# A change to a kernel

A Trainium2 kernel in raw Bass. Each change is traced through the code before it is run; then its result is given, and at the end why.

## The inputs

From the reference program:

~~~python
D_MODEL = 1024
BATCH = 1
SEQ = 256
DEPTH = 2
GRID_W = 64
CTX_LEN = 256
D_MIX = D_MODEL
CONF_W = D_MIX // 4
SCONV_W = D_MIX // 4
LRU_W = D_MIX // 2
MIX_HEAD_DIM = 64
MIX_HEADS = D_MIX // MIX_HEAD_DIM
CONF_K = 31
SCONV_K = 3
LRU_CONV_K = 4
CONF_PAD = ((CONF_K - 1) // 2, (CONF_K - 1) // 2)
SCONV_PAD = ((SCONV_K - 1) // 2, (SCONV_K - 1) // 2)
LRU_PAD = (LRU_CONV_K // 2, LRU_CONV_K - 1 - LRU_CONV_K // 2)
LRU_HEAD_DIM = 64
LRU_HEADS = LRU_W // LRU_HEAD_DIM
LRU_C = 8.0
D_FF = ((8 * D_MODEL // 3 + 127) // 128) * 128
N_EXPERTS = 8
TOP_K = 2
N_DENSE = (DEPTH + 1) // 2
N_MOE = DEPTH // 2
EPS = 1e-6
SPLITS = (CONF_W, 2 * CONF_W, 2 * CONF_W + SCONV_W, 2 * CONF_W + 2 * SCONV_W,
          2 * CONF_W + 3 * SCONV_W, 2 * CONF_W + 3 * SCONV_W + LRU_W)
W_IN_COLS = 2 * CONF_W + 3 * SCONV_W + 2 * LRU_W
C_X_START = SPLITS[4]
C_X_END = SPLITS[5]
kernel_name = 'hybrid_conformer_shortconv_rglru_moe_dit'
~~~

The reference program's inputs, by name, type and shape:

~~~text
x: float32 [1, 256, 1024]
c: float32 [1, 1024]
ctx: float32 [1, 256, 1024]
c_ctx: float32 [1024]
w_mod: float32 [2, 1024, 6144]
b_mod: float32 [2, 6144]
g_norm1: float32 [2, 1024]
g_norm2: float32 [2, 1024]
w_in: float32 [2, 1024, 2304]
conf_w: float32 [2, 31, 256]
conf_b: float32 [2, 256]
conf_ln_g: float32 [2, 256]
conf_ln_b: float32 [2, 256]
sconv_w: float32 [2, 3, 256]
lru_conv_w: float32 [2, 4, 512]
lru_conv_b: float32 [2, 512]
lru_wa: float32 [2, 2, 8, 64, 64]
lru_ba: float32 [2, 2, 512]
lru_wx: float32 [2, 2, 8, 64, 64]
lru_bx: float32 [2, 2, 512]
lru_lam: float32 [2, 2, 512]
g_mix: float32 [2, 1024]
w_out: float32 [2, 1024, 1024]
ffn_w1: float32 [1, 1024, 2816]
ffn_w3: float32 [1, 1024, 2816]
ffn_w2: float32 [1, 2816, 1024]
router_w: float32 [1, 1024, 8]
router_b: float32 [1, 8]
moe_w1: float32 [1, 8, 1024, 2816]
moe_w3: float32 [1, 8, 1024, 2816]
moe_w2: float32 [1, 8, 2816, 1024]
g_final: float32 [1024]
~~~

## The kernel

This version passes the check below. Parts that the changes do not touch are left out, as marked.

~~~python
import concourse.bass as bass
from concourse import mybir
from contextlib import ExitStack
F32 = mybir.dt.float32
F32R = mybir.dt.float32r
I32 = mybir.dt.int32
U32 = mybir.dt.uint32
ALU = mybir.AluOpType
ACT = mybir.ActivationFunctionType
AXX = mybir.AxisListType.X
P = 128
D = 1024
KD = D // P
NC = 256
NX = 256
T = NC + NX
GRID = 64
ROWS = NX // GRID
DFF = 2816
KF = DFF // P
KG = KF // 2
# ... lines 22 to 28 stand in the diff
CONF_PAD = CONF_K // 2
CW = 2048
RAW = 5
SPL = 3
WIN_ORDER = [0, 1, 4, 3, 2, 5, 6, 7, 8]
NWIN, NWOUT = 9, 4
UP, DOWN = 2 * KF // 2, KF // 2
PER_EXPERT = UP + DOWN
# ... lines 37 to 39 left out
E_SLOT = [s for n in (5, 5, 4, 5, 5, 4, 5) for s in range(n)]
assert len(E_SLOT) == PER_EXPERT and max(E_SLOT) < RAW
GATHER = UP + 4
UPC = [(m, 2 * q, 2, 1024 * g, 1024) for g in range(2) for m in range(2) for q in range(4)]
# ... lines 44 to 46 left out
W1_FIRST, W3_FIRST = (0, 8, 16), (4, 12, 19)
# ... lines 48 to 50 left out
SEL_AT, PICK_AT = 5, UP
# ... lines 52 to 59 left out
def parts_at(where, j):
    return [p for p in where if where[p] == j]
# ... lines 62 to 81 left out
]):
    _t, _rows = table(_parts)
    for _name, _row, _k in _t:
# ... lines 85 to 90 stand in the diff
    def __call__(self, *name):
        self.n += 1
        if name and not self.again:
            assert name not in self.marks
            self.marks[name] = self.n
        return 1
SPLIT = [("w_in", 0, c) for c in WIN_ORDER] + [("w_out", 0, c) for c in range(NWOUT)]
# ... lines 98 to 109 left out
def schedule():
    chunks = [("x", 0), ("x", 1)] + [("mod", 0, j) for j in range(NORM1)] + SPLIT[:SPL]
# ... lines 112 to 116 left out
POS = {c: n for n, c in enumerate(CHUNKS)}
def width(c):
    return KG * P if c[0] == "down" else CW
def program(nc, a, out, known, marks):
    def at(*name):
        return known[name] if known else 1
    ctx = ExitStack()
    with ctx:
        def sem(name):
            return ctx.enter_context(nc.semaphore(name))
        cursor = [-(-nc.sbuf_base // 64) * 64]
        def sb(name, shape, dt=F32):
            size = 4
            for s in shape[1:]:
                size *= s
            t = nc.alloc_sbuf_tensor_at(name, shape, dt, offset=cursor[0])
            cursor[0] += -(-size // 32) * 32
            return t
        ident = sb("ident", [P, P])
        ones_d = sb("ones_d", [P, P])
        ones_h = sb("ones_h", [P, KD, HEADS])
        eps = sb("eps", [P, 1])
# ... lines 139 to 148 left out
        raw = sb("raw", [P, RAW, CW])
# ... lines 150 to 155 left out
        rs = sb("rs", [P, T])
# ... lines 157 to 165 left out
        sp_ = sb("sp_", [P, 2, NC + 2 + NX + 2 * GRID])
        y = sb("y", [P, KD, T])
        assert cursor[0] <= nc.sbuf_usable_end, cursor[0]
        cursor[0] = area
# ... lines 170 to 173 left out
        cursor[0] = rest
        rows_sb = sb("rows_sb", [P, 4, P])
        cursor[0] = rest
        f_hi = sb("f_hi", [P, KG, T], F32R)
        f_lo = sb("f_lo", [P, KG, T], F32R)
        cursor[0] = area
        hT = sb("hT", [P, KD, NX])
        ht_hi = sb("ht_hi", [P, 2, D], F32R)
        ht_lo = sb("ht_lo", [P, 2, D], F32R)
        sel = sb("sel", [P, 2, CAP], F32R)
        selT = sb("selT", [P, NX], F32R)
        hc_hi = sb("hc_hi", [P, KD, CAP], F32R)
# ... lines 186 to 191 stand in the diff
        y_lo = sb("y_lo", [P, D], F32R)
        rw = sb("rw", [P, KD, NE])
        rb = sb("rb", [1, NE])
# ... lines 195 to 202 left out
        comb = sb("comb", [P, 2, TURNS])
        pos = sb("pos", [P, 2, TURNS])
        pos1 = sb("pos1", [P, 2, 1])
        cw1 = sb("cw1", [P, 2, 1])
        warm = sb("warm", [P, 1])
        slot_w = sb("slot_w", [P, 1])
        full = sb("full", [P, NE])
        rev = sb("rev", [P, NE])
        again = sb("again", [P, 2, 8])
        again_i = sb("again_i", [P, 2, 8], I32)
        key = sb("key", [P, NE])
        skey = sb("skey", [P, NE])
        thr = sb("thr", [P, NE])
# ... lines 216 to 223 stand in the diff
        assert cursor[0] <= nc.sbuf_usable_end, cursor[0]
        cursor[0] = gates_at
        one = sb("one", [1, P])
        before = sb("before", [P, P])
        all1 = sb("all1", [P, P])
        iota_s = sb("iota_s", [P, CAP])
# ... lines 230 to 232 left out
        hidx = sb("hidx", [P, 256])
        gsx = sb("gsx", [P, 256])
        y_x = sb("y_x", [P, 256])
# ... lines 236 to 241 stand in the diff
        fo = sb("fo", [P, 2, D])
        bank = [ctx.enter_context(nc.psum_tensor(f"bank{i}", [P, 512], F32)) for i in range(8)]
        MOD, STAT = bank[6], bank[7]
        pe_done, act_done, dve_done, pool_done = sem("pe_done"), sem("act_done"), sem("dve_done"), sem("pool_done")
        table_in, gate_in, rout_in, stored = sem("table_in"), sem("gate_in"), sem("rout_in"), sem("stored")
        raw_in = [sem(f"raw_in{s}") for s in range(RAW)]
# ... lines 248 to 253 stand in the diff
            arrived[c] = level[n % RAW]
        e_arrived, e_level = [], [0] * RAW
        for j in range(PER_EXPERT):
            e_level[E_SLOT[j]] += 16
            e_arrived.append(e_level[E_SLOT[j]])
# ... lines 259 to 289 left out
                w = a["ffn_w2"][0].rearrange("(k p) c -> p k c", p=P)
                return w[:, KG * l:KG * l + KG, P * c[2]:P * c[2] + P]
            return (a["ctx"] if l == 0 else a["x"])[0].rearrange("(t p) c -> p t c", p=P)
# ... lines 293 to 300 stand in the diff
            return STAT[:, 0:256] if j % 2 else MOD[:, 256:512]
        def evacuated(c):
# ... lines 303 to 318 left out
        def _(sp):
            def load(c):
                n = POS[c]
                slot = raw[:, n % RAW, :]
                if n >= RAW:
                    sp.wait_ge(free_sem(CHUNKS[n - RAW]), at(*free_name(CHUNKS[n - RAW])))
                if c[0] == "up":
                    dst = slot.rearrange("p (k w c) -> p k w c", k=KD, w=2)
                    f = P * (KG * c[1] + c[2])
                    for w, name in enumerate(("ffn_w1", "ffn_w3")):
                        src = a[name][0].rearrange("(k p) c -> p k c", p=P)[:, :, f:f + P]
# ... lines 330 to 334 left out
            def gate_weights(l):
                for w, name in enumerate(("lru_wa", "lru_wx")):
                    for d in range(2):
                        src = a[name][l, d].rearrange("(t u) i j -> u i t j", u=2)
                        for u in range(2):
                            half = slice(64 * u, 64 * u + 64)
                            sp.dma_start(G[half, 8 * d + 4 * w:8 * d + 4 * w + 4, half], src[u])\
                              .then_inc(gate_in, 16)
            for n, (parts, _, _) in enumerate(TABLES):
                for name, row, rows in parts:
                    src = a[name]
# ... lines 346 to 351 left out
            sp.wait_ge(pool_done, at("G_zero"))
            gate_weights(0)
            for c in CHUNKS[2 + NORM1:]:
                if c == ("up", 0, 5):
# ... lines 356 to 374 stand in the diff
                before = max([i for i in range(j) if E_SLOT[i] == E_SLOT[j]], default=None)
                if before is None:
                    sp.wait_ge(dve_done, at("e_lo", last[E_SLOT[j]]) - K + shift)
                elif before < SPL:
                    sp.wait_ge(dve_done, at("next_lo", before) - K + shift)
                else:
                    sp.wait_ge(dve_done, at("e_lo", before) + shift)
                if top:
                    sp.wait_ge(x_pe, at("x_mm", last[E_SLOT[j]] if before is None else before))
# ... lines 384 to 390 stand in the diff
                sp.wait_ge(free_sem(c), at(*free_name(c)))
            sp.wait_ge(pe_done, at("mm", ORD[("w_out", 1, NWOUT - 1)]))
            sp.dma_start(rw[:, :, :], a["router_w"][0].rearrange("(k p) e -> p k e", p=P)).then_inc(rout_in, 16)
            sp.dma_start(rb[:, :], a["router_b"]).then_inc(rout_in, 16)
# ... lines 395 to 423 stand in the diff
        @block.gpsimd
        def _(pool):
            def own():
                if pool_n.n:
                    pool.wait_ge(pool_done, pool_n.n)
            for m, v in ((ident, 0.0), (ones_d, 1.0 / D), (eps, EPS)):
                own()
                nc.gpsimd.memset(m[:, :], v).then_inc(pool_done, pool_n())
            own()
            nc.gpsimd.affine_select(out=ident[:, :], in_=ident[:, :], compare_op=ALU.not_equal, fill=1.0, base=0,
                                    pattern=[[-1, P]], channel_multiplier=1).then_inc(pool_done, pool_n("ident"))
# ... lines 435 to 478 left out
            nc.gpsimd.iota(iota_e[:, :], pattern=[[1, NE]], base=0, channel_multiplier=0,
                           allow_small_or_imprecise_dtypes=True).then_inc(pool_done, pool_n())
            own()
            nc.gpsimd.affine_select(out=before[:, :], in_=before[:, :], compare_op=ALU.is_gt, fill=0.0, base=0,
                                    pattern=[[1, P]], channel_multiplier=-1).then_inc(pool_done, pool_n("routing"))
            own()
            nc.gpsimd.memset(thr[:, :], 8.0 * (CAP + 1) - 0.5).then_inc(pool_done, pool_n())
            own()
            nc.gpsimd.memset(cap[:, :], float(CAP)).then_inc(pool_done, pool_n())
            own()
# ... lines 489 to 494 stand in the diff
                own()
                nc.gpsimd.memset(gm[XCAP * g:XCAP * g + XCAP, g:g + 1], 1.0).then_inc(pool_done, pool_n())
                own()
                nc.gpsimd.iota(iota_x[:, XCAP * g:XCAP * g + XCAP], pattern=[[1, XCAP]], base=CAP, channel_multiplier=0,
                               allow_small_or_imprecise_dtypes=True)\
                    .then_inc(pool_done, pool_n(*(("caps",) if g == XGROUP - 1 else ())))
            for nothing in (y_hi, y_lo, selT):
                own()
                nc.gpsimd.memset(nothing[:, :].bitcast(F32), 0.0).then_inc(pool_done, pool_n(*(("no_y",) if nothing is selT else ())))
        @block.tensor
        def _(pe):
            def mm(dst, lhsT, rhs, first, last):
                return nc.tensor.matmul(dst, lhsT, rhs, start=first, stop=last)
# ... lines 508 to 537 left out
            def modulation(l, j):
                c = ("mod", l, j)
                slot = POS[c] % RAW
# ... lines 541 to 688 left out
            def back(d0, done, count, name, top=False):
                for d in range(d0, d0 + 4):
                    dst = bank[BACK[d // 2]][:, 256 * (d % 2):256 * (d % 2) + 256]
                    mm(dst, y_hi[:, P * d:P * d + P], selT[:, :], True, False)
                    i = mm(dst, y_lo[:, P * d:P * d + P], selT[:, :], False, not top)
                    if top:
                        i = mm(dst, y_x[:, P * (d % 2):P * (d % 2) + P], selTx[:, d // 2, :], False, True)
                i.then_inc(done, count(name, d0 // 4))
            def x_mm(j):
                slot = raw[:, E_SLOT[j], :]
                pe.wait_ge(exp_in[E_SLOT[j]], e_arrived[j])
                if j < UP:
                    m, k0, nk, c0, nc_ = UPC[j]
                    bw = 256 if nc_ == 1024 else P
                    col = P if nc_ == 256 else 0
# ... lines 704 to 712 left out
                else:
                    for kk in range(2):
                        k = 2 * (j - UP) + kk
                        u, place = x_place(k)
# ... lines 717 to 722 left out
            def x_turn(n, b):
# ... lines 724 to 726 left out
                for t in range(2):
                    i = nc.tensor.transpose(bank[b][:, P * t:P * t + P], hidx[:, P * t:P * t + P], ident[:, :])
                i.then_inc(x_pe, xpe_n("x_turn", n))
            def x_sel():
                for t in range(2):
                    mm(bank[7][:, 256:257], sel_x[:, t, :].bitcast(F32), cw1[:, t, :], t == 0, t == 1)
# ... lines 733 to 738 stand in the diff
                    for n, (src, t) in enumerate([(ht_hi, 0), (ht_hi, 1), (ht_lo, 0), (ht_lo, 1)]):
                        i = mm(bank[Y_X][:, XCAP * k:XCAP * k + XCAP], src[:, t, P * k:P * k + P],
                               sel_x[:, t, 0:XCAP], n == 0, n == 3)
                i.then_inc(x_pe, xpe_n("x_gather"))
            def expert(turn_no, top=False, top_back=False):
                de, ae = turn_no * Kd, turn_no * Ka
                def turn(p):
# ... lines 746 to 759 left out
                def up(j):
                    m, k0, nk, c0, nc_ = UPC[j]
# ... lines 762 to 805 left out
                for j in range(UP, PER_EXPERT):
# ... lines 807 to 830 left out
                    if j == GATHER + 1:
                        gather("next_gather", 1)
            pe.wait_ge(dve_done, at("first_sel"))
# ... lines 834 to 841 stand in the diff
            expert(0, top=True)
            marks[("per_expert", "pe")] = pe_n.n - n0
# ... lines 844 to 861 stand in the diff
            i.then_inc(fin_pe, fpe_n("fin_ms"))
            for t in range(2):
                for d in range(KD):
                    pe.wait_ge(fin_dve, at("fin_y", d))
                    i = nc.tensor.transpose(bank[2 * t + d // 4][:, P * (d % 4):P * (d % 4) + P],
                                            fy[:, d, P * t:P * t + P], ident[:, :])
                i.then_inc(fin_pe, fpe_n("fin_turn", t))
        @block.scalar
        def _(act):
# ... lines 871 to 890 left out
            def h_high(l, w, which, dst, name):
                for d in range(KD):
                    act.wait_ge(dve_done, at("t", l, w, d))
                    for s in which:
                        shift = modT[:, l, 8 * (0 if w == 1 else 3) + d, s:s + 1]
# ... lines 896 to 1061 left out
            def expert(turn_no, top=False):
                pp, de = turn_no * Kp, turn_no * Kd
                act.wait_ge(act_done, at("table") - Ka + turn_no * Ka)
                nc.scalar.activation(warm[:, :], eps[:, :], ACT.Silu).then_inc(act_done, act_n("table"))
                def hd_high(p):
                    n = part_cols(p) // P
                    act.wait_ge(pe_done, at("e_turn", p) + pp)
                    nc.scalar.activation(hd_hi[:, 4 * p:4 * p + n, :],
                                         bank[6 + p % 2][:, 0:n * P].rearrange("p (k c) -> p k c", c=CAP), ACT.Copy)\
                        .then_inc(act_done, act_n("e_hd_hi", p))
                for j in range(PER_EXPERT):
                    n = j + SPL
                    act.wait_ge(pe_done, at("e_mm", j) + pp)
                    if j == PER_EXPERT - 1:
                        act.wait_ge(dve_done, at("e_slot_w") + de)
                        for half in range(2):
                            nc.scalar.activation(y_hi[:, 512 * half:512 * half + 512], bank[4 + half][:, :], ACT.Copy,
                                                 scale=slot_w[:, :]).then_inc(act_done, act_n("e_y_hi", half))
                    if n < PER_EXPERT:
                        e_hi(n, pp, turn_no * e_level[E_SLOT[n]], "e_hi")
                    else:
                        n -= PER_EXPERT
                        e_hi(n, pp, (turn_no + 1) * e_level[E_SLOT[n]], "next_hi")
                    if j == SEL_AT:
                        act.wait_ge(pe_done, at("e_turned") + pp)
                        nc.scalar.activation(selT[:, :], bank[6][:, 0:NX], ACT.Copy)\
                            .then_inc(act_done, act_n("e_selT"))
                    for p in parts_at(TURN_AT, j - 1):
                        hd_high(p)
                    for p in parts_at(SILU_AT, j):
                        if p >= 2:
                            act.wait_ge(dve_done, at("e_hid", p - 2) + de)
                        nc.scalar.activation(gs[:, p % 2, 0:part_cols(p)], bank[p % 2][:, 0:part_cols(p)], ACT.Silu)\
                            .then_inc(act_done, act_n("e_silu", p))
                    if top:
                        x_step(j)
                    if j in (GATHER + 1, GATHER + 2):
                        gathered(pp, "next_gather", j - GATHER - 1, "next_hc")
            for j in range(SPL):
                e_hi(j, 0, 0, "first_hi")
            for part in range(2):
                gathered(0, "first_gather", part, "first_hc")
            n0 = act_n.n
# ... lines 1105 to 1119 stand in the diff
            for t in range(2):
                act.wait_ge(fin_pe, at("fin_turn", t))
                nc.scalar.activation(fo[:, t, 0:512], bank[2 * t][:, :], ACT.Copy)\
                    .then_inc(fin_act, fact_n("fin_o", t))
        @block.vector
        def _(dve):
            V = nc.vector
            def own(back=0):
                dve.wait_ge(dve_done, dve_n.n - back)
# ... lines 1129 to 1139 left out
            def normed(l, w, which, low_part):
# ... lines 1141 to 1149 left out
                def lo_of(d):
                    dve.wait_ge(act_done, at("h_hi", l, w, d))
                    for s in which:
                        shift = modT[:, l, 8 * (0 if w == 1 else 3) + d, s:s + 1]
# ... lines 1154 to 1449 left out
            V.tensor_scalar(pos[:, :, 0:NE], pos[:, :, 0:NE], -1.0, None, ALU.add).then_inc(dve_done, dve_n())
            V.tensor_scalar(rev[:, :], iota_e[:, :], -1.0, float(NE), ALU.mult, ALU.add).then_inc(dve_done, dve_n())
            own()
            V.scalar_tensor_tensor(key[:, :], MOD[:, RANK + 2 * NE:RANK + 3 * NE], float(NE), rev[:, :],
                                   ALU.mult, ALU.add).then_inc(dve_done, dve_n())
            own()
            V.max(skey[:, :], key[:, :]).then_inc(dve_done, dve_n())
            own()
            V.max_index(order_u[:, :], skey[:, :], key[:, :]).then_inc(dve_done, dve_n())
# ... lines 1459 to 1466 stand in the diff
                    dve.wait_ge(act_done, at("ht_hi", t, half))
                    V.tensor_tensor(ht_lo[:, t, cols], bank[2 * t + half][:, :], ht_hi[:, t, cols].bitcast(F32),
                                    ALU.subtract).then_inc(dve_done, dve_n())
            Kp, Ka, Kd = (at("per_expert", x) for x in ("pe", "act", "dve"))
            def pick(turn, name, shift):
                dve.wait_ge(dve_done, dve_n.n + shift)
                c = dve.value_load(col_i[0:1, bass.ds(turn, 1)], min_val=0, max_val=TURNS - 1)
                column = bass.ds(c, 1)
                V.tensor_copy(pos1[:, :, :], pos[:, :, column]).then_inc(dve_done, dve_n())
                V.tensor_copy(cw1[:, :, :], comb[:, :, column]).then_inc(dve_done, dve_n())
                dve.wait_ge(dve_done, dve_n.n + shift)
                for t in range(2):
                    V.tensor_scalar(sel[:, t, :], iota_s[:, :], pos1[:, t, :], None, ALU.is_equal)\
                        .then_inc(dve_done, dve_n(*((name,) if t else ())))
            def e_low(j, shift, high, name):
# ... lines 1482 to 1491 stand in the diff
                if j == SEL_AT + 1:
                    dve.wait_ge(x_pe, at("x_turned"))
                    V.tensor_copy(slot_wx[:, :], bank[7][:, 256:257]).then_inc(x_dve, xdve_n("x_slot_w"))
                    for g in range(XGROUP):
                        V.tensor_scalar(selTx[:, g, :], bank[7][:, 0:NX], gm[:, g:g + 1], None, ALU.mult)\
                            .then_inc(x_dve, xdve_n(*(("x_selT",) if g == XGROUP - 1 else ())))
                for n in parts_at(X_HID_AT, j):
# ... lines 1499 to 1504 left out
            def expert(turn_no, top=False):
# ... lines 1506 to 1513 left out
                for j in range(PER_EXPERT):
# ... lines 1515 to 1540 left out
                    for p in parts_at(TURN_AT, j - 2):
                        hd_low(p)
                    if n < PER_EXPERT:
                        e_low(n, ae, "e_hi", "e_lo")
                    else:
                        e_low(n - PER_EXPERT, ae, "next_hi", "next_lo")
                    if j == PICK_AT:
# ... lines 1548 to 1611 stand in the diff
            dve.wait_ge(fin_act, at("fin_sd"))
            V.reciprocal(rs[:, 0:NX], rs[:, 0:NX]).then_inc(fin_dve, fdve_n())
            dve.wait_ge(fin_dve, fdve_n.n)
            for d in range(KD):
                V.scalar_tensor_tensor(fy[:, d, :], xT[:, d, NC:T], colv("g_final", d), rs[:, 0:NX],
                                       ALU.mult, ALU.mult).then_inc(fin_dve, fdve_n("fin_y", d))
            for t in range(2):
                dve.wait_ge(fin_act, at("fin_o", t))
                V.tensor_copy(fo[:, t, 512:D], bank[2 * t + 1][:, :])\
                    .then_inc(fin_dve, fdve_n(*(("fin_out",) if t else ())))
# ... lines 1622 to 1625 left out
def build(nc, shapes, known):
    aps = {n: nc.dram_tensor(f"in_{n}", shape, F32, kind="ExternalInput").ap() for n, shape in shapes.items()}
    out = nc.dram_tensor("out_0", (1, NX, D), F32, kind="ExternalOutput").ap()
    marks = {}
    program(nc, aps, out, known, marks)
    return marks
def kernel(**inputs):
# ... lines 1633 to 1637 left out
    marks = build(bacc.Bacc("TRN2", target_bir_lowering=False, num_devices=1), shapes, None)
# ... lines 1639 to 1642 left out
~~~

## The check

Each version is built for the chip and then run in the instruction-level simulator with its race detector on. The run must end, and the outputs must be finite and agree with the reference within bounds. A version can fail by a data race, a semaphore race, a deadlock, NaN or inf, wrong values, a read of memory that it has not written, or a refusal by the build. The simulator fills memory that was never written with NaN and refuses most reads of bytes that still belong to an earlier tile. The race detector takes semaphore waits and drains, with what follows from them, as order. Queue order serves between TensorE's matmuls and transposes, except in the row-tile case below; on another engine it does not order a compute instruction's write after an earlier compute instruction's read, whatever the distance. It also counts as data races, when nothing orders them, two engines on one PSUM bank and 32-partition quadrant, reads included; two matmuls from different row tiles of one tiling mode into one bank and quadrant; and two Pool instructions in which different Q7 cores both read or both write the same 16 partitions, the cores being counted from each operand's start partition. A wait on an engine's compute instruction covers its earlier compute instructions. Most reads of SBUF or PSUM bytes last written under another tensor's name are refused, padding included.

## Change 1, to the kernel above

~~~diff
--- before.py
+++ after.py
@@ -22,7 +22,13 @@
 NE = 8
 CAP = 128
 MORE = 3
+NT = 4
+NS = NE - NT
 TURNS = NE + MORE + 1
+SCAP = 64
+S_SILU_AT = {0: 3, 1: 11, 2: 18}
+S_HID_AT = {0: 7, 1: 15, 2: 21}
+S_TURN_AT = {0: 8, 1: 16, 2: 22}
 HEADS = D // 64
 EPS = 1e-6
 CONF_K, SCONV_K, LRU_K = 31, 3, 4
@@ -85,6 +91,10 @@
         COL[_name] = COLS + _row
     TABLES.append((_t, _rows, COLS))
     COLS += _rows
+def s_place(kt):
+    if kt < 16:
+        return 4 * (kt // 8) + kt % 4, kt % 8 // 4
+    return (8 + kt % 2, (kt - 16) // 2) if kt < 20 else (10, kt - 20)
 class Count:
     def __init__(self, marks):
         self.n, self.marks, self.again = 0, marks, False
@@ -186,6 +196,7 @@
         hc_lo = sb("hc_lo", [P, KD, CAP], F32R)
         gs = sb("gs", [P, 2, 512])
         hid = sb("hid", [P, 2, 512])
+        hds = nc.alloc_sbuf_tensor_at("hds", [P, KF // 2, P], F32, offset=cursor[0])
         hd_hi = sb("hd_hi", [P, KF, CAP], F32R)
         hd_lo = sb("hd_lo", [P, KF, CAP], F32R)
         y_hi = sb("y_hi", [P, D], F32R)
@@ -216,8 +227,15 @@
         cap = sb("cap", [P, NE])
         order_u = sb("order_u", [P, NE], U32)
         order_f = sb("order_f", [P, TURNS])
-        order_i = sb("order_i", [P, TURNS], I32)
-        col_i = sb("col_i", [P, TURNS], I32)
+        order_t = sb("order_t", [P, TURNS])
+        order_i = sb("order_i", [P, TURNS + 1], I32)
+        col_i = sb("col_i", [P, TURNS + 1], I32)
+        extra = sb("extra", [P, 8])
+        extra_i = sb("extra_i", [P, 1], I32)
+        pos1_s = sb("pos1_s", [P, 2, 1])
+        cw1_s = sb("cw1_s", [P, 2, 1])
+        slot_ws = sb("slot_ws", [P, 1])
+        gm_s = sb("gm_s", [P, 2])
         slot_wx = sb("slot_wx", [P, 1])
         gm = sb("gm", [P, XGROUP])
         selTx = sb("selTx", [P, XGROUP, NX])
@@ -236,6 +254,9 @@
         assert cursor[0] <= gates_at + 16 * P * 4, cursor[0]
         cursor[0] = area
         hdx = sb("hdx", [P, 6, P])
+        hcs = sb("hcs", [P, KD, SCAP])
+        y_s = sb("y_s", [P, 512])
+        sel_s = sb("sel_s", [P, 2, P], F32R)
         cursor[0] = area
         fq = sb("fq", [P, KD, NX])
         fy = sb("fy", [P, KD, NX])
@@ -248,6 +269,8 @@
         exp_in = [sem(f"exp_in{s}") for s in range(RAW)]
         fin_dve, fin_act, fin_pe = sem("fin_dve"), sem("fin_act"), sem("fin_pe")
         x_dve, x_act, x_pe = sem("x_dve"), sem("x_act"), sem("x_pe")
+        s_dve, s_act, s_pe = sem("s_dve"), sem("s_act"), sem("s_pe")
+        s_in = [sem(f"s_in{s}") for s in range(RAW)]
         arrived, level = {}, [0] * RAW
         for n, c in enumerate(CHUNKS):
             level[n % RAW] += 32 if c[0] == "up" else 16
@@ -293,8 +316,9 @@
         pe_n, act_n, dve_n, pool_n = (Count(marks) for _ in range(4))
         fpe_n, fact_n, fdve_n = (Count(marks) for _ in range(3))
         xpe_n, xact_n, xdve_n = (Count(marks) for _ in range(3))
+        spe_n, sact_n, sdve_n = (Count(marks) for _ in range(3))
         LOGIT, RANK = 256, 288
-        BACK = (2, 3, 6, 7)
+        BACK, BACK_S = (2, 3, 6, 7), (1, 3, 5, 7)
         def mod_rows(l, j):
             if l == 0 and j < NORM1:
                 return bank[j % 6][:, 0:256]
@@ -356,19 +380,19 @@
                     sp.wait_ge(pe_done, at("gate", 0, 7))
                     gate_weights(1)
                 load(c)
-            def expert_chunk(e, j):
+            def expert_chunk(e, j, landed):
                 slot = raw[:, E_SLOT[j], :]
                 if j < UP:
                     m, k0, nk, c0, nc_ = UPC[j]
                     src = a[("moe_w1", "moe_w3")[m]][0].rearrange("e (k p) c -> (e k) p c", p=P)
                     src = src[bass.ds(e * KD + k0, nk), :, c0:c0 + nc_]
                     sp.dma_start(slot.rearrange("p (k c) -> p k c", k=nk), src.rearrange("k p c -> p k c"))\
-                      .then_inc(exp_in[E_SLOT[j]], 16)
+                      .then_inc(landed[E_SLOT[j]], 16)
                 else:
                     src = a["moe_w2"][0].rearrange("e (k p) c -> (e k) p c", p=P)
                     src = src[bass.ds(e * KF + 2 * (j - UP), 2), :, :]
                     sp.dma_start(slot.rearrange("p (k c) -> p k c", k=2), src.rearrange("k p c -> p k c"))\
-                      .then_inc(exp_in[E_SLOT[j]], 16)
+                      .then_inc(landed[E_SLOT[j]], 16)
             K = at("per_expert", "dve")
             last = {E_SLOT[j]: j for j in range(PER_EXPERT)}
             def slot_free(j, shift, top):
@@ -384,7 +408,7 @@
             def chunks(e, j0, j1, shift, top=False):
                 for j in range(j0, j1):
                     slot_free(j, shift, top)
-                    expert_chunk(e, j)
+                    expert_chunk(e, j, exp_in)
             def expert_of(turn):
                 return sp.value_load(order_i[0:1, bass.ds(turn, 1)], min_val=0, max_val=NE - 1)
             for c in CHUNKS[-RAW:]:
@@ -395,29 +419,50 @@
             sp.wait_ge(dve_done, at("order"))
             e = expert_of(0)
             for j in range(RAW):
-                expert_chunk(e, j)
+                expert_chunk(e, j, exp_in)
             sp.wait_ge(dve_done, at("first_lo", SPL - 1))
             chunks(e, RAW, PER_EXPERT, 0, True)
             e = expert_of(1)
             chunks(e, 0, RAW, K, True)
-            with sp.Fori(1, NE - 1, 1) as turn:
+            with sp.Fori(1, NT - 1, 1) as turn:
                 e = expert_of(turn)
                 chunks(e, RAW, PER_EXPERT, turn * K)
                 e = expert_of(turn + 1)
                 chunks(e, 0, RAW, (turn + 1) * K)
-            e = expert_of(NE - 1)
-            chunks(e, RAW, PER_EXPERT, (NE - 1) * K)
+            e = expert_of(NT - 1)
+            chunks(e, RAW, PER_EXPERT, (NT - 1) * K)
             sp.wait_ge(dve_done, at("again"))
-            e = expert_of(NE)
-            chunks(e, 0, SPL, NE * K)
+            e = expert_of(NT)
+            chunks(e, 0, SPL, NT * K)
             with sp.Fori(0, MORE, 1) as r:
-                e = expert_of(NE + r)
-                after = expert_of(NE + 1 + r)
+                e = expert_of(NT + r)
+                after = expert_of(NT + 1 + r)
                 left = sp.value_load(again_i[0:1, 0, bass.ds(r, 1)], min_val=0, max_val=NE)
                 with sp.If(left > 0):
-                    chunks(e, SPL, PER_EXPERT, (NE + r) * K)
-                    chunks(after, 0, SPL, (NE + 1 + r) * K)
+                    chunks(e, SPL, PER_EXPERT, (NT + r) * K)
+                    chunks(after, 0, SPL, (NT + 1 + r) * K)
                 sp.nop()
+            done = (NT - 1 + sp.value_load(extra_i[0:1, 0:1], min_val=0, max_val=MORE)) * K
+            Ks = at("per_s", "pe")
+            def s_chunks(e, j0, j1, shift, first=False):
+                for j in range(j0, j1):
+                    before = max([i for i in range(j) if E_SLOT[i] == E_SLOT[j]], default=None)
+                    if before is not None:
+                        sp.wait_ge(s_pe, at("s_mm", before) + shift)
+                    elif first:
+                        sp.wait_ge(dve_done, (at("next_lo", j) if j < SPL else at("e_lo", last[E_SLOT[j]])) + done)
+                    else:
+                        sp.wait_ge(s_pe, at("s_mm", last[E_SLOT[j]]) - Ks + shift)
+                    expert_chunk(e, j, s_in)
+            e = expert_of(NE)
+            s_chunks(e, 0, RAW, 0, True)
+            with sp.Fori(0, NS - 1, 1) as turn:
+                e = expert_of(turn + NE)
+                s_chunks(e, RAW, PER_EXPERT, turn * Ks)
+                e = expert_of(turn + NE + 1)
+                s_chunks(e, 0, RAW, (turn + 1) * Ks)
+            e = expert_of(TURNS - 1)
+            s_chunks(e, RAW, PER_EXPERT, (NS - 1) * Ks)
             sp.wait_ge(fin_dve, at("fin_out"))
             sp.dma_start(out[0].rearrange("(t p) c -> p t c", p=P), fo[:, :, :]).then_inc(stored, 16)
             sp.wait_ge(stored, 16)
@@ -489,6 +534,20 @@
             nc.gpsimd.memset(gm[:, :], 0.0).then_inc(pool_done, pool_n())
             own()
             nc.gpsimd.memset(thr[:, 0:1], 8.0 * (CAP + XCAP + 1) - 0.5).then_inc(pool_done, pool_n())
+            own()
+            nc.gpsimd.memset(thr[:, NT:NE], 8.0 * (SCAP + 1) - 0.5).then_inc(pool_done, pool_n())
+            own()
+            nc.gpsimd.memset(cap[:, NT:NE], float(SCAP)).then_inc(pool_done, pool_n())
+            own()
+            nc.gpsimd.memset(gm_s[:, :], 0.0).then_inc(pool_done, pool_n())
+            for g in range(2):
+                own()
+                nc.gpsimd.memset(gm_s[SCAP * g:SCAP * g + SCAP, g:g + 1], 1.0).then_inc(pool_done, pool_n())
+            own()
+            nc.gpsimd.memset(order_i[:, TURNS:TURNS + 1], 0).then_inc(pool_done, pool_n())
+            own()
+            nc.gpsimd.memset(col_i[:, TURNS:TURNS + 1], 0).then_inc(pool_done, pool_n())
+            own()
             own()
             nc.gpsimd.memset(cap[:, 0:1], float(CAP + XCAP)).then_inc(pool_done, pool_n())
             for g in range(XGROUP):
@@ -733,6 +792,79 @@
                 for t in range(2):
                     i = nc.tensor.transpose(bank[7][:, P * t:P * t + P], sel_x[:, t, :].bitcast(F32), ident[:, :])
                 i.then_inc(x_pe, xpe_n("x_turned"))
+            def s_gather(b, name):
+                for k in range(KD):
+                    for n, (src, t) in enumerate([(ht_hi, 0), (ht_hi, 1), (ht_lo, 0), (ht_lo, 1)]):
+                        i = mm(bank[b][:, SCAP * k:SCAP * k + SCAP], src[:, t, P * k:P * k + P],
+                               sel_s[:, t, 0:SCAP], n == 0, n == 3)
+                i.then_inc(s_pe, spe_n(name))
+            def s_back(d0, done, count, name):
+                for d in range(d0, d0 + 4):
+                    i = mm(bank[BACK_S[d // 2]][:, 256 * (d % 2):256 * (d % 2) + 256],
+                           y_s[:, P * (d % 4):P * (d % 4) + P], selTx[:, d // 4, :], True, True)
+                i.then_inc(done, count(name, d0 // 4))
+            def s_expert(n, first=False):
+                Kd, Ka = at("per_s", "dve"), at("per_s", "act")
+                sd, sa = n * Kd, n * Ka
+                def turned(g):
+                    pe.wait_ge(s_dve, at("s_hid", g) + sd)
+                    if g:
+                        pe.wait_ge(s_act, at("s_hd", g - 1) + sa)
+                    for t in range(4 if g < 2 else 3):
+                        i = nc.tensor.transpose(bank[6][:, P * t:P * t + P], hid[:, 0, P * t:P * t + P], ident[:, :])
+                    i.then_inc(s_pe, spe_n("s_turn", g))
+                if first:
+                    pe.wait_ge(act_done, at("next_hc") + more_a)
+                else:
+                    pe.wait_ge(s_dve, at("s_hc") - Kd + sd)
+                for j in range(PER_EXPERT):
+                    slot = raw[:, E_SLOT[j], :]
+                    if j in W1_FIRST[1:]:
+                        pe.wait_ge(s_act, at("s_silu", W1_FIRST.index(j) - 1) + sa)
+                    if j in W3_FIRST[1:]:
+                        pe.wait_ge(s_dve, at("s_hid", W3_FIRST.index(j) - 1) + sd)
+                    if j == W3_FIRST[0] and first:
+                        pe.wait_ge(s_dve, at("s_add", 3))
+                    pe.wait_ge(s_in[E_SLOT[j]], e_arrived[j] + n * e_level[E_SLOT[j]])
+                    if j < UP:
+                        m, k0, nk, c0, nc_ = UPC[j]
+                        bw, col = nc_ // 2, 256 if nc_ == 256 else 0
+                        for kk in range(nk):
+                            for g in range(2):
+                                o = nc_ * kk + bw * g
+                                i = mm(bank[2 * m][SCAP * g:SCAP * g + SCAP, col:col + bw], hcs[:, k0 + kk, :],
+                                       slot[:, o:o + bw], k0 + kk == 0, k0 + kk == KD - 1)
+                    else:
+                        for kk in range(2):
+                            k = 2 * (j - UP) + kk
+                            u, place = s_place(k)
+                            pe.wait_ge(s_act, at("s_hd", k // 8) + sa)
+                            for g in range(2):
+                                o = D * kk + 512 * g
+                                i = mm(bank[4][SCAP * g:SCAP * g + SCAP, :], hds[:, u, SCAP * place:SCAP * place + SCAP],
+                                       slot[:, o:o + 512], k == 0, k == KF - 1)
+                    i.then_inc(s_pe, spe_n("s_mm", j))
+                    if j == 0 and first:
+                        for half in range(2):
+                            pe.wait_ge(dve_done, at("e_y", half) + more_d)
+                            back(4 * half, s_pe, spe_n, "s_back")
+                    elif j == 0:
+                        pe.wait_ge(s_act, at("s_y") - Ka + sa)
+                        pe.wait_ge(s_dve, at("s_selT") - Kd + sd)
+                        for half in range(2):
+                            s_back(4 * half, s_pe, spe_n, "s_back")
+                    if j == SEL_AT:
+                        pe.wait_ge(s_dve, at("s_add", KD - 1) + sd)
+                        for t in range(2):
+                            mm(bank[5][:, 256:257], sel_s[:, t, :].bitcast(F32), cw1_s[:, t, :], t == 0, t == 1)
+                        for t in range(2):
+                            i = nc.tensor.transpose(bank[5][:, P * t:P * t + P], sel_s[:, t, :].bitcast(F32), ident[:, :])
+                        i.then_inc(s_pe, spe_n("s_turned"))
+                    for g in parts_at(S_TURN_AT, j):
+                        turned(g)
+                    if j == GATHER:
+                        pe.wait_ge(s_dve, at("s_sel") + sd)
+                        s_gather(7, "s_gather")
             def x_gather():
                 pe.wait_ge(x_dve, at("x_sel"))
                 for k in range(KD):
@@ -834,8 +966,11 @@
             for part in range(2):
                 gather("first_gather", part)
             x_gather()
+            pe.wait_ge(s_dve, at("s_first_sel"))
+            s_gather(3, "s_first_gather")
             pe.wait_ge(act_done, at("first_hc"))
             pe.wait_ge(x_dve, at("x_hc"))
+            pe.wait_ge(s_dve, at("s_first_hc"))
             pe.wait_ge(dve_done, at("first_lo", SPL - 1))
             pe.wait_ge(pool_done, at("no_y"))
             n0 = pe_n.n
@@ -844,18 +979,27 @@
             pe_n.n, pe_n.again = n0, True
             expert(1, top_back=True)
             pe_n.n = n0
-            with pe.Fori(2, NE, 1) as e:
+            with pe.Fori(2, NT, 1) as e:
                 expert(e)
             pe_n.n = n0
             pe.wait_ge(dve_done, at("again"))
             with pe.Fori(0, MORE, 1) as r:
                 left = pe.value_load(again_i[0:1, 0, bass.ds(r, 1)], min_val=0, max_val=NE)
                 with pe.If(left > 0):
-                    expert(r + NE)
+                    expert(r + NT)
                 pe.nop()
-            pe.wait_ge(fin_dve, at("last_y"))
+            done = NT - 1 + pe.value_load(extra_i[0:1, 0:1], min_val=0, max_val=MORE)
+            more_d, more_a = done * Kd, done * Ka
+            n0 = spe_n.n
+            s_expert(0, first=True)
+            marks[("per_s", "pe")] = spe_n.n - n0
+            spe_n.n, spe_n.again = n0, True
+            with pe.Fori(1, NS, 1) as n:
+                s_expert(n)
+            pe.wait_ge(s_act, at("s_y") + (NS - 1) * at("per_s", "act"))
+            pe.wait_ge(s_dve, at("s_hc") + (NS - 1) * at("per_s", "dve"))
             for half in range(2):
-                back(4 * half, fin_pe, fpe_n, "last_back")
+                s_back(4 * half, fin_pe, fpe_n, "last_back")
             for d in range(KD):
                 pe.wait_ge(fin_dve, at("fin_sq", d))
                 i = mm(bank[5][:, 0:NX], ones_d[:, :], fq[:, d, :], d == 0, d == KD - 1)
@@ -1105,15 +1249,39 @@
             expert(0, top=True)
             marks[("per_expert", "act")] = act_n.n - n0
             act_n.n, act_n.again = n0, True
-            with act.Fori(1, NE, 1) as e:
+            with act.Fori(1, NT, 1) as e:
                 expert(e)
             act_n.n = n0
             act.wait_ge(dve_done, at("again"))
             with act.Fori(0, MORE, 1) as r:
                 left = act.value_load(again_i[0:1, 0, bass.ds(r, 1)], min_val=0, max_val=NE)
                 with act.If(left > 0):
-                    expert(r + NE)
+                    expert(r + NT)
                 act.nop()
+            def s_expert(n):
+                sp_, sd = n * at("per_s", "pe"), n * at("per_s", "dve")
+                for j in range(PER_EXPERT):
+                    for g in parts_at(S_SILU_AT, j):
+                        w = 512 if g < 2 else 384
+                        act.wait_ge(s_pe, at("s_mm", j) + sp_)
+                        if g:
+                            act.wait_ge(s_dve, at("s_hid", g - 1) + sd)
+                        nc.scalar.activation(gs[:, 0, 0:w], bank[0][:, 0:w], ACT.Silu).then_inc(s_act, sact_n("s_silu", g))
+                    for g in parts_at(S_TURN_AT, j):
+                        u = 4 if g < 2 else 3
+                        act.wait_ge(s_pe, at("s_turn", g) + sp_)
+                        nc.scalar.activation(hds[:, 4 * g:4 * g + u, :],
+                                             bank[6][:, 0:u * P].rearrange("p (u c) -> p u c", c=P), ACT.Copy)\
+                            .then_inc(s_act, sact_n("s_hd", g))
+                act.wait_ge(s_pe, at("s_mm", PER_EXPERT - 1) + sp_)
+                act.wait_ge(s_dve, at("s_slot_w") + sd)
+                nc.scalar.activation(y_s[:, :], bank[4][:, :], ACT.Copy, scale=slot_ws[:, :]).then_inc(s_act, sact_n("s_y"))
+            n0 = sact_n.n
+            s_expert(0)
+            marks[("per_s", "act")] = sact_n.n - n0
+            sact_n.n, sact_n.again = n0, True
+            with act.Fori(1, NS, 1) as n:
+                s_expert(n)
             act.wait_ge(fin_pe, at("fin_ms"))
             nc.scalar.activation(rs[:, 0:NX], bank[5][:, 0:NX], ACT.Sqrt, bias=eps[:, :])\
                 .then_inc(fin_act, fact_n("fin_sd"))
@@ -1459,8 +1627,11 @@
             own()
             V.tensor_copy(order_f[:, 0:NE], order_u[:, :]).then_inc(dve_done, dve_n())
             own()
-            V.tensor_copy(order_i[:, 0:NE], order_f[:, 0:NE]).then_inc(dve_done, dve_n("order"))
-            V.tensor_copy(col_i[:, 0:NE], order_f[:, 0:NE]).then_inc(dve_done, dve_n())
+            dve.wait_ge(pool_done, at("caps"))
+            V.tensor_copy(order_i[:, 0:NT], order_f[:, 0:NT]).then_inc(dve_done, dve_n("order"))
+            V.tensor_copy(order_i[:, NE:TURNS], order_f[:, NT:NE]).then_inc(dve_done, dve_n())
+            V.tensor_copy(col_i[:, 0:NT], order_f[:, 0:NT]).then_inc(dve_done, dve_n())
+            V.tensor_copy(col_i[:, NE:TURNS], order_f[:, NT:NE]).then_inc(dve_done, dve_n())
             for t in range(2):
                 for half in range(2):
                     cols = slice(512 * half, 512 * half + 512)
@@ -1482,10 +1653,10 @@
                 dve.wait_ge(act_done, at(high, j) + shift)
                 V.tensor_tensor(w_lo[:, j % SPL, :], raw[:, E_SLOT[j], :], w_hi[:, j % SPL, :].bitcast(F32),
                                 ALU.subtract).then_inc(dve_done, dve_n(name, j))
-            def add_back(d, done, level, count, name):
+            def add_back(d, done, level, count, name, banks=BACK):
                 dve.wait_ge(done, level)
                 V.scalar_tensor_tensor(xT[:, d, NC:T],
-                                       bank[BACK[d // 2]][:, 256 * (d % 2):256 * (d % 2) + 256],
+                                       bank[banks[d // 2]][:, 256 * (d % 2):256 * (d % 2) + 256],
                                        modT[:, 1, 40 + d, 1:2], xT[:, d, NC:T], ALU.mult, ALU.add)\
                     .then_inc(*count(name, d))
             def x_step(j):
@@ -1548,64 +1719,111 @@
                         pick(turn_no + 1, "next_sel", de)
                 dve.wait_ge(dve_done, dve_n.n + de)
                 V.memset(slot_w[:, :], 0.0).then_inc(dve_done, dve_n("e_end"))
+            def s_pick(turn, shift, name):
+                c = dve.value_load(col_i[0:1, bass.ds(turn, 1)], min_val=0, max_val=TURNS - 1)
+                column = bass.ds(c, 1)
+                V.tensor_copy(pos1_s[:, :, :], pos[:, :, column]).then_inc(s_dve, sdve_n())
+                V.tensor_copy(cw1_s[:, :, :], comb[:, :, column]).then_inc(s_dve, sdve_n())
+                dve.wait_ge(s_dve, sdve_n.n + shift)
+                for t in range(2):
+                    for g in range(2):
+                        V.tensor_scalar(sel_s[:, t, SCAP * g:SCAP * g + SCAP], iota_s[:, 0:SCAP], pos1_s[:, t, :], None,
+                                        ALU.is_equal).then_inc(s_dve, sdve_n(*((name,) if t and g else ())))
             pick(0, "first_sel", 0)
-            dve.wait_ge(pool_done, at("caps"))
             for t in range(2):
                 V.tensor_scalar(sel_x[:, t, :], iota_x[:, :], pos1[:, t, :], None, ALU.is_equal)\
                     .then_inc(x_dve, xdve_n(*(("x_sel",) if t else ())))
-            V.tensor_tensor(key[:, :], skey[:, :], thr[:, :], ALU.subtract).then_inc(dve_done, dve_n())
-            own()
-            V.scalar_tensor_tensor(full[:, :], key[:, :], 0.0, rev[:, :], ALU.is_gt, ALU.mult)\
-                .then_inc(dve_done, dve_n())
-            own()
-            V.max(again[:, 0, :], full[:, :]).then_inc(dve_done, dve_n())
-            own()
-            V.tensor_scalar(again[:, 1, :], again[:, 0, :], -1.0, float(NE), ALU.mult, ALU.add)\
-                .then_inc(dve_done, dve_n())
-            own()
-            V.tensor_scalar(again[:, 1, :], again[:, 1, :], float(NE - 1), None, ALU.min).then_inc(dve_done, dve_n())
-            own()
-            V.tensor_copy(again_i[:, :, :], again[:, :, :]).then_inc(dve_done, dve_n())
-            own()
-            V.tensor_scalar(order_f[:, NE:TURNS], iota_s[:, NE:TURNS], 0.0, None, ALU.add).then_inc(dve_done, dve_n())
-            own()
-            V.tensor_copy(col_i[:, NE:TURNS], order_f[:, NE:TURNS]).then_inc(dve_done, dve_n())
-            own()
-            for r in range(MORE + 1):
-                at_r = dve.value_load(again_i[0:1, 1, r:r + 1], min_val=0, max_val=NE - 1)
-                V.tensor_copy(order_f[:, NE + r:NE + r + 1], order_f[:, bass.ds(at_r, 1)]).then_inc(dve_done, dve_n())
-                V.tensor_copy(full[:, r:r + 1], cap[:, bass.ds(at_r, 1)]).then_inc(dve_done, dve_n())
-            own()
-            V.tensor_copy(order_i[:, NE:TURNS], order_f[:, NE:TURNS]).then_inc(dve_done, dve_n("again"))
-            own()
-            for r in range(MORE + 1):
-                e = dve.value_load(order_i[0:1, NE + r:NE + r + 1], min_val=0, max_val=NE - 1)
-                for t in range(2):
-                    V.tensor_tensor(pos[:, t, NE + r:NE + r + 1], pos[:, t, bass.ds(e, 1)], full[:, r:r + 1],
-                                    ALU.subtract).then_inc(dve_done, dve_n())
-                V.tensor_copy(comb[:, :, NE + r:NE + r + 1], comb[:, :, bass.ds(e, 1)]).then_inc(dve_done, dve_n())
+            s_pick(NE, 0, "s_first_sel")
             for j in range(SPL):
                 e_low(j, 0, "first_hi", "first_lo")
             dve.wait_ge(x_pe, at("x_gather"))
             V.tensor_copy(hcx[:, :, :], bank[Y_X][:, 0:KD * XCAP].rearrange("p (k c) -> p k c", c=XCAP))\
                 .then_inc(x_dve, xdve_n("x_hc"))
+            dve.wait_ge(s_pe, at("s_first_gather"))
+            V.tensor_copy(hcs[:, :, :], bank[3][:, :].rearrange("p (k c) -> p k c", c=SCAP))\
+                .then_inc(s_dve, sdve_n("s_first_hc"))
+            V.tensor_tensor(key[:, :], skey[:, :], thr[:, :], ALU.subtract).then_inc(dve_done, dve_n())
+            own()
+            V.scalar_tensor_tensor(full[:, :], key[:, :], 0.0, rev[:, :], ALU.is_gt, ALU.mult)\
+                .then_inc(dve_done, dve_n())
+            own()
+            V.max(again[:, 0, :], full[:, :]).then_inc(dve_done, dve_n())
+            own()
+            V.tensor_scalar(again[:, 1, :], again[:, 0, :], -1.0, float(NE), ALU.mult, ALU.add)\
+                .then_inc(dve_done, dve_n())
+            own()
+            V.tensor_scalar(again[:, 1, :], again[:, 1, :], float(NE - 1), None, ALU.min).then_inc(dve_done, dve_n())
+            own()
+            V.tensor_copy(again_i[:, :, :], again[:, :, :]).then_inc(dve_done, dve_n())
+            own()
+            V.tensor_scalar(extra[:, :], again[:, 0, :], 1.0, None, ALU.min).then_inc(dve_done, dve_n())
+            own()
+            for r in range(1, MORE):
+                V.tensor_tensor(extra[:, 0:1], extra[:, 0:1], extra[:, r:r + 1], ALU.add).then_inc(dve_done, dve_n())
+                own()
+            V.tensor_copy(extra_i[:, :], extra[:, 0:1]).then_inc(dve_done, dve_n())
+            V.tensor_scalar(order_t[:, NE:TURNS], iota_s[:, NE:TURNS], 0.0, None, ALU.add).then_inc(dve_done, dve_n())
+            own()
+            V.tensor_copy(col_i[:, NT:NE], order_t[:, NE:TURNS]).then_inc(dve_done, dve_n())
+            for r in range(MORE + 1):
+                at_r = dve.value_load(again_i[0:1, 1, r:r + 1], min_val=0, max_val=NE - 1)
+                V.tensor_copy(order_t[:, r:r + 1], order_f[:, bass.ds(at_r, 1)]).then_inc(dve_done, dve_n())
+                V.tensor_copy(full[:, r:r + 1], cap[:, bass.ds(at_r, 1)]).then_inc(dve_done, dve_n())
+            own()
+            V.tensor_copy(order_i[:, NT:NE], order_t[:, 0:MORE + 1]).then_inc(dve_done, dve_n("again"))
+            own()
+            for r in range(MORE + 1):
+                e = dve.value_load(order_i[0:1, NT + r:NT + r + 1], min_val=0, max_val=NE - 1)
+                for t in range(2):
+                    V.tensor_tensor(pos[:, t, NE + r:NE + r + 1], pos[:, t, bass.ds(e, 1)], full[:, r:r + 1],
+                                    ALU.subtract).then_inc(dve_done, dve_n())
+                V.tensor_copy(comb[:, :, NE + r:NE + r + 1], comb[:, :, bass.ds(e, 1)]).then_inc(dve_done, dve_n())
             n0 = dve_n.n
             expert(0, top=True)
             K = dve_n.n - n0
             marks[("per_expert", "dve")] = K
             dve_n.n, dve_n.again = n0, True
-            with dve.Fori(1, NE, 1) as e:
+            with dve.Fori(1, NT, 1) as e:
                 expert(e)
-            dve.wait_ge(dve_done, n0 + NE * K)
+            dve.wait_ge(dve_done, n0 + NT * K)
             dve_n.n = n0
             with dve.Fori(0, MORE, 1) as r:
                 left = dve.value_load(again_i[0:1, 0, bass.ds(r, 1)], min_val=0, max_val=NE)
                 with dve.If(left > 0):
-                    expert(r + NE)
+                    expert(r + NT)
                 dve.nop()
-            V.memset(warm[:, :], 0.0).then_inc(fin_dve, fdve_n("last_y"))
+            def s_expert(n, first=False):
+                sp_, sa, sd = (n * at("per_s", x) for x in ("pe", "act", "dve"))
+                for d in range(KD):
+                    add_back(d, s_pe, at("s_back", d // 4) + sp_, lambda *name: (s_dve, sdve_n(*name)), "s_add",
+                             BACK if first else BACK_S)
+                dve.wait_ge(s_pe, at("s_turned") + sp_)
+                V.tensor_copy(slot_ws[:, :], bank[5][:, 256:257]).then_inc(s_dve, sdve_n("s_slot_w"))
+                for g in range(2):
+                    V.tensor_scalar(selTx[:, g, :], bank[5][:, 0:NX], gm_s[:, g:g + 1], None, ALU.mult)\
+                        .then_inc(s_dve, sdve_n(*(("s_selT",) if g else ())))
+                for g, j in S_HID_AT.items():
+                    w = 512 if g < 2 else 384
+                    dve.wait_ge(s_act, at("s_silu", g) + sa)
+                    dve.wait_ge(s_pe, at("s_mm", j) + sp_)
+                    if g:
+                        dve.wait_ge(s_pe, at("s_turn", g - 1) + sp_)
+                    V.tensor_tensor(hid[:, 0, 0:w], gs[:, 0, 0:w], bank[2][:, 0:w], ALU.mult)\
+                        .then_inc(s_dve, sdve_n("s_hid", g))
+                dve.wait_ge(s_dve, sdve_n.n + sd)
+                s_pick(n + NE + 1, sd, "s_sel")
+                dve.wait_ge(s_pe, at("s_gather") + sp_)
+                V.tensor_copy(hcs[:, :, :], bank[7][:, :].rearrange("p (k c) -> p k c", c=SCAP))\
+                    .then_inc(s_dve, sdve_n("s_hc"))
+                dve.wait_ge(s_dve, sdve_n.n + sd)
+            n0 = sdve_n.n
+            s_expert(0, first=True)
+            marks[("per_s", "dve")] = sdve_n.n - n0
+            sdve_n.n, sdve_n.again = n0, True
+            with dve.Fori(1, NS, 1) as n:
+                s_expert(n)
             for d in range(KD):
-                add_back(d, fin_pe, at("last_back", d // 4), lambda *name: (fin_dve, fdve_n(*name)), "last_add")
+                add_back(d, fin_pe, at("last_back", d // 4), lambda *name: (fin_dve, fdve_n(*name)), "last_add", BACK_S)
                 dve.wait_ge(fin_dve, fdve_n.n)
                 V.tensor_tensor(fq[:, d, :], xT[:, d, NC:T], xT[:, d, NC:T], ALU.mult)\
                     .then_inc(fin_dve, fdve_n("fin_sq", d))
~~~

### Trace

1. The hunks in order.
- Constants: NT=4, NS=4, SCAP=64, and the S_* tables.
- `s_place` is new.
- `hds` is placed at the offset of `hd_hi`.
- `order_i` and `col_i` grow to 13 columns. Small tensors `order_t`, `extra`, `pos1_s`, `cw1_s`, `slot_ws`, `gm_s` are new.
- `hcs`, `y_s`, `sel_s` are placed after `hdx` at `area`.
- Semaphores s_dve, s_act, s_pe, s_in[5] and counters are new. BACK_S=(1,3,5,7).
- SP: main turns shrink to 4 plus the overflow turns, then four small turns fed through `s_in`.
- Pool: thr, cap, gm_s and the tail columns.
- PE: `s_gather`, `s_back`, `s_expert`, a first gather into bank 3, and the last back moved to BACK_S.
- ACT: `s_expert` (silu, `hds`, `y_s`).
- DVE: order tables, `s_pick`, the overflow table moved, `s_expert`, and the final adds with BACK_S.

2. Are the order tables consistent? `order_i` 0..3 holds ranks 0..3, 8..11 holds ranks 4..7, and 4..7 holds overflow turns. `col_i[4..7]` gets `iota_s[8..11]`, so overflow turn r uses pos column 8+r. The last overflow turn picks index 4+2+1=7, column 11. The last small turn picks 3+8+1=12, which the Pool memset fills before "caps"; DVE waits "caps". In bounds and written.

3. Can more than three experts overflow? Ranks 4..7 overflow at 65 or more tokens; eight such experts would need 520 of 512 assignments. With rank 0 at 161 and ranks 1..5 at 65 the sum is 486, giving three overflows; one more needs 551. Ranks 0 and 1 at 129 leave room for only rank 4 among ranks 4..7 (453). MORE=3 suffices. `extra` sums three values clipped to 1, so `done` = 3+extra names the last main turn that ran.

4. SBUF aliasing at `area`: hdx takes bytes 0..3071, hcs 3072..5119, y_s 5120..7167, sel_s 7168..8191. hT is 8·256·4=8192 bytes, so the new tensors end where ht_hi begins. The first sel_s write follows the ht_lo subtractions, which wait on ht_hi, itself fed by the PE transposes. The writer of `hcs` is "s_first_hc", which PE waits for; ACT writes `y_s` before any s_back. Whether anything else reads hT later stands in omitted lines.

5. Slot handover, first small turn: slots 0..2 wait `next_lo(j)+done`, slots 3 and 4 wait `e_lo(31)` and `e_lo(32)` plus done, so raw is no longer read. j=5 waits s_mm(0). Middle trip turn=1: slot 0 for turn 2 waits s_mm(28)-Ks+2Ks, that is s_mm(28) of turn 1. Last trip: shift 3Ks. The PE level is `e_arrived[j] + n*e_level`. These agree.

6. Up-projection layout: for j=0, g=1, the output is bank 0 partitions 64..127, from weight columns 512..1023. Both outputs use all 128 rows of the array and separate quadrants, so their start flags do not meet, as the Trainium skill's PSUM page has it: zero regions are bank × quadrant. Transposing block t gives u=t with place 0 for kt=t and place 1 for kt=4+t, as `s_place` says. The third group fills columns 0..255 and then 256..383 (kt=20,21 at u=10). The placement holds.

7. Banks in the first small turn. The PE enters after next_hc. Bank 0 is free. `back` waits e_y and writes 2,3,6,7. Bank 2 is retaken at j=4 after s_add 3. Bank 5 at j=5 waits s_add 7, before the bank 6 transposes at j=8. Bank 4 at j=22 follows the e_y waits. Bank 7 at j=26 waits s_sel. All closed.

8. Banks from the second small turn on. At j=0 PE waits s_y (bank 4 read, y_s ready) and s_selT, having waited s_hc at the top (bank 7 read). s_back writes 1,3,5,7. Bank 5 is next written at j=5, behind `pe.wait_ge(s_dve, at("s_add", KD - 1) + sd)`. That wait matters, because BACK_S[2]=5 carries d=4 and d=5.

9. Buffers within small turns: `hid` for g waits s_turn g-1. `gs` for g waits s_hid g-1. `sel_s` and `cw1_s` are rewritten after s_turned. `hcs` is rewritten after s_gather, behind all up matmuls. `selTx` is rewritten after s_turned, later than s_back. `hds` is rewritten after the next s_turn, behind the down matmuls. None is open. No cycle appears either: the s_add, s_hid, s_sel, s_gather order is the same on PE and DVE.

10. Does the tail have the guard of step 8? PE waits s_y and s_hc of turn 3, then issues `s_back(4 * half, fin_pe, fpe_n, "last_back")` for both halves: d=0,1 to bank 1, d=2,3 to bank 3, d=4,5 to bank 5, d=6,7 to bank 7. Next on PE:
`pe.wait_ge(fin_dve, at("fin_sq", d))`
`i = mm(bank[5][:, 0:NX], ones_d[:, :], fq[:, d, :], d == 0, d == KD - 1)`.
For d=0 this needs only fin_sq 0, which DVE posts after last_add 0 and one square.

11. DVE meanwhile goes on with last_add 1, 2, 3 and then d=4, reading `bank[BACK_S[2]][:, 0:256]`, bank 5 columns 0..255. Its waits are fin_pe last_back 1 and its own fin_dve. Neither orders it against the PE's d=0 matmul with start=True, which overwrites exactly those columns. PE's wait of fin_sq 0 covers no read of d=4 or d=5; for those, fin_sq 4 and 5 come too late. With the old BACK=(2,3,6,7), bank 5 held no back result, so the tail needed no such wait.

12. Other tail overlaps: fq[4] and above, over hcs, y_s and sel_s, are written after last_back 1, and fq[3] over hcs is behind all up matmuls. These close. The final transposes into banks 0..3 wait fin_y, behind every last_add.

13. Weighing: the build shows no illegal operand in the printed lines, and everything up to the tail is ordered. Step 10's matmul on bank 5 and DVE's reads for d=4,5 are unordered on every schedule, on one bank and all its quadrants. The value of d=4 would also be lost, but the race detector should report first. The forecast is a data race on PSUM bank 5.

Verdict before the run: it fails with a data race (chance of passing: 4 in 100).

### Result

The version failed with a data race.

~~~text
PsumBankConflict: PSUM bank conflict (core 0): DVE READ(bank5) and the earlier PE WRITE(bank5) both use PSUM bank 5, partitions 0-31, and nothing orders them: the earlier instruction is PE instruction #6820 and engine DVE is only synchronized with PE instructions through #6817.
Prior Instruction I-9849 :  PE Matmult wait:S[fin_dve]>=6 out=[dt.float32@bank5_set:[[512, 128], [1, 256]]] in=[dt.float32@fq_152_set+512:[[2048, 128], [1, 256]], dt.float32@ones_d_50_set:[[128, 128], [1, 128]]] start_tensor_calc=False stop_tensor_calc=False tile_size=(128, 128) tile_position=(0, 0) 
Current Instruction I-14586 : DVE TensorScalarPtr wait:S[fin_pe]>=2 out=[dt.float32@xT_62_set+2304:[[4096, 128], [1, 256]]] in=[dt.float32@bank5_set:[[512, 128], [1, 256]], dt.float32@modT_56_set+185:[[192, 128], [1, 1]], dt.float32@xT_62_set+2304:[[4096, 128], [1, 256]]] op0=AluOpType.mult reverse0=False op1=AluOpType.add reverse1=False apply_transpose=False is_tensor_scalar_addr=False is_scalar_tensor_tensor=True is_tensor_tensor_scan=False negate_second_output=False  update:S[fin_dve]++1
~~~

## Trying a fix

Steps 10 and 11 found this. PE #6820, behind `fin_dve>=6`, is the d=2 matmul into bank 5; the DVE read at `xT` offset 2304 is last_add 4, ordered only through PE #6817. PE must first wait beyond last_add 5, bank 5's last reader.

~~~diff
--- before.py
+++ after.py
@@ -1002,5 +1002,5 @@
                 s_back(4 * half, fin_pe, fpe_n, "last_back")
             for d in range(KD):
-                pe.wait_ge(fin_dve, at("fin_sq", d))
+                pe.wait_ge(fin_dve, at("fin_sq", max(d, 5)))
                 i = mm(bank[5][:, 0:NX], ones_d[:, :], fq[:, d, :], d == 0, d == KD - 1)
             i.then_inc(fin_pe, fpe_n("fin_ms"))
~~~

`fin_sq` 5 follows last_add 4 and 5 on DVE, so the first write to bank 5 comes after both reads. DVE needs only `last_back` for those adds, already issued, so no cycle arises. No count or allocation changes. The run reached the tail, and the later transposes wait for `fin_y`, so what remains is mainly a value error in the small turns that the race hid. Chance of passing: 88 in 100.

The patched version passed the check.

The run confirms that the missing order between DVE's reads of bank 5 and the sum written there was the fault; it was not run on a chip. The patch cures it: the first sum now follows the reads for d=4 and d=5. It gives up the overlap of the early sums with the adds up to d=5, and waits one square beyond what the reads need. Bank 4 would also do, for the sum and its Sqrt read, since PE has waited for `s_y`.

## Why change 1 failed

The rule is the check's: two engines on one PSUM bank and quadrant need an order, and the PSUM page agrees. In the starting kernel `BACK` was `(2,3,6,7)`, so bank 5 held no back result.

A chip would be harmed (not run). The d=0 matmul can overwrite d=4's columns before they are added, and the PSUM page says overlapping accesses raise `PSUM_COLLISION`.

The trace in hindsight. The forecast was right. Steps 10 and 11 decided it and hold. Step 11 followed the d=0 matmul; the message names the d=2 one, with the same missing order and the same DVE read for d=4.

Step 3 used 161 as rank 0's overflow count, which needs XCAP=32, a value in left-out lines. Its overflow counts are also one too high for expert 0, if the slice of `MOD` in `key` holds the token counts (left out): `rev` is 8 there, so at 64 tokens the key is 8·64+8=520, above the `thr` of 519.5. The bound of three overflows still holds with the lower counts. Step 4 left later readers of hT open, and step 6 rested on the partly left-out `UPC`. The patched version, which differs only in the wait before the sum, brings out no fault from those doubts in the simulator.

To carry over. When a change moves results to other PSUM banks, list every later access to the new banks, reads by another engine and the code after the last loop included, and check that it is ordered after the last read of the result and not only after the first.
